# A change to a kernel

A Trainium2 kernel in raw Bass. Each change is traced through the code before it is run; then its result is given, and at the end why.

## The inputs

From the reference program:

~~~python
D_MODEL = 1024
BATCH = 1
SEQ = 512
DEPTH = 1
CHUNK = 64
Q_BLOCK = 128
HEAD_DIM = 64
H_FOX = 8
H_CHK = 8
W_FOX = H_FOX * HEAD_DIM
W_CHK = H_CHK * HEAD_DIM
LEFT_CHUNKS = 8
MAX_REL = 128
N_REL = 2 * MAX_REL + 1
N_BRANCH = 2
D_FF = 4 * D_MODEL
EPS = 1e-6
NEG = -1e30
N_IN = 3 * W_FOX + H_FOX + 3 * W_CHK + N_BRANCH * D_MODEL
SPLITS = tuple(np.cumsum([W_FOX, W_FOX, W_FOX, H_FOX, W_CHK, W_CHK, W_CHK]).tolist())
DEPTH_2 = 2
N_EVEN = (DEPTH_2 + 1) // 2
N_ODD = DEPTH_2 // 2
DN_ALPHA = (2.0 * DEPTH_2) ** 0.25
DN_BETA = (8.0 * DEPTH_2) ** -0.25
LN_EPS = 1e-5
RMS_EPS = 1e-6
GLA_HEADS = 4
GLA_DK = 64
GLA_DV = 128
GLA_GATE_RANK = 16
GLA_TAU = 16.0
GLA_QK = GLA_HEADS * GLA_DK
GLA_V = GLA_HEADS * GLA_DV
GLA_SPLITS = (GLA_QK, GLA_QK, GLA_V, GLA_V, GLA_GATE_RANK)
GLA_IN = sum(GLA_SPLITS)
GLA_OFFSETS = tuple(int(o) for o in np.cumsum(GLA_SPLITS)[:-1])
RW_HEADS = 8
RW_N = 64
RW_W = RW_HEADS * RW_N
RW_DECAY_RANK = 64
RW_A_RANK = 64
RW_GATE_RANK = 160
def setup_inputs(seed=0):
    out = dict(first_inputs(seed))
    for name, value in second_inputs(seed + 1).items():
        if name != "x":
            out[name + "_2"] = value
    return out
def setup_inputs(seed=0):
    import zlib
    import numpy as np
    out = dict(_drawn_inputs(seed))
    spreads = {}
    factors = {'norm1': 7.732,
     'norm2': 3.188,
     'gla_gate_b_2': 7.721,
     'gla_norm_g_2': 8.0,
     'rwkv_w2_2': 2.979,
     'rwkv_a0_2': 8.0,
     'rwkv_k_k_2': 8.0,
     'rwkv_k_a_2': 8.0,
     'rwkv_r_k_2': 3.261,
     'rwkv_ln_g_2': 8.0,
     'rwkv_ln_b_2': 8.0,
     'mla_q_norm_g_2': 8.0,
     'mla_w_q_b_2': 3.131,
     'mla_kv_norm_g_2': 8.0}
    for name, (base, spread) in spreads.items():
        noise = np.random.default_rng([zlib.crc32(name.encode()), seed]).standard_normal(out[name].shape)
        drawn = base * np.exp(spread * noise) if base else spread * noise
        out[name] = __import__('jax').numpy.asarray(drawn.astype(out[name].dtype))
    for name, factor in factors.items():
        out[name] = (out[name] * factor).astype(out[name].dtype)
    return out
~~~

## The kernel

This version passes the check below. Parts that the changes do not touch are left out, as marked.

~~~python
import math
from contextlib import ExitStack
import numpy as np
import concourse.bass as bass
from concourse import mybir
F32 = mybir.dt.float32
F32R = mybir.dt.float32r
BF16 = mybir.dt.bfloat16
I32 = mybir.dt.int32
ACT = mybir.ActivationFunctionType
ALU = mybir.AluOpType
AX = mybir.AxisListType
P = 128
T = 512
D = 1024
KD = D // P
# ... lines 17 to 24 left out
DN_ALPHA = 4.0 ** 0.25
GLA_IN, RW_IN = 1552, 1824
MAX_REL = 128
class Signal:
    def __init__(self, sem):
        self.sem, self.base = sem, 0
    def at(self, n):
        return self.sem, n + self.base
class Chain:
    def __init__(self, eng, signal, before=0):
        self.eng, self.counter, self.before, self.n = eng, signal, before, 0
# ... lines 36 to 39 left out
class Core:
    def __init__(self, nc, ctx):
        self.nc, self.ctx, self.counters, self.stage_no = nc, ctx, {}, 0
    def sb(self, ctx, name, shape, dtype=F32, side="left"):
# ... lines 44 to 48 left out
    def sig(self, name):
        if name not in self.counters:
            self.counters[name] = Signal(self.ctx.enter_context(self.nc.semaphore(name)))
        return self.counters[name]
# ... lines 53 to 56 left out
def spread(ap, count, axis=1):
# ... lines 58 to 63 left out
def constants_stage(core, A):
    nc, ctx = core.nc, core.ctx
    core.x = core.sb(ctx, "x", [P, KD, T])
    core.ident = core.sb(ctx, "ident", [P, P])
    core.ident16 = core.sb(ctx, "ident16", [P, P], BF16)
    core.ones = core.sb(ctx, "ones", [P, P])
    core.mean_ones = core.sb(ctx, "mean_ones", [P, P])
    core.head_ones = core.sb(ctx, "head_ones", [P, P])
    core.head_ident = core.sb(ctx, "head_ident", [P, HD])
    core.causal_mask = core.sb(ctx, "causal_mask", [P, P], BF16)
    core.chunk_mask = core.sb(ctx, "chunk_mask", [P, P], BF16)
    core.tri = core.sb(ctx, "tri", [P, 3, P])
    core.in_chunk = core.sb(ctx, "in_chunk", [P, CPT, HD])
    core.scan_keep = core.sb(ctx, "scan_keep", [P, T])
    core.pick_pair_head = core.sb(ctx, "pick_pair_head", [P, 4, P])
# ... lines 79 to 89 left out
    places, at = [], 0
    for name, src in vectors:
# ... lines 92 to 97 left out
    core.vec = core.sb(ctx, "vec", [P, row_tiles * P])
    core.v = {name: core.vec[:, at:at + n] for name, _, at, n in places}
    with ExitStack() as c:
# ... lines 101 to 173 left out
        def _(e):
            e.wait_ge(*turned.at(1))
            e.activation(core.vec[:, :], bank[0][:, 0:row_tiles * P], ACT.Copy).then_inc(copied.sem, 1)
            for k in range(KD):
                e.wait_ge(*turned.at(k + 2))
                e.activation(core.x[:, k, :], bank[(k + 1) % 2][:, :], ACT.Copy).then_inc(copied.sem, 1)
    core.ended(**COUNT_FROM)
    core.ended(loaded_x=16, loaded_rows=16 * len(places), masks=core.n_masks, rows_zero=1,
               turned=KD + 1, copied=KD + 1)
def activations(core, ctx):
    core.AH = core.sb(ctx, "act_hi", [P, KD, T], F32R)
    core.AL = core.sb(ctx, "act_lo", [P, KD, T], F32R)
class Span:
    def __init__(self, signal, n):
        self.sem, self.before = signal.sem, signal.base
        signal.base += n
    def at(self, n):
        return self.sem, n + self.before
class Part:
    def __init__(self, g, kt, tiles, pieces):
        self.g, self.kt, self.tiles, self.pieces, self.n = g, kt, tiles, pieces, kt * tiles * P
        assert self.n <= KD * P
class Weights:
    LOADS = 3
    def __init__(self, core, ctx):
        self.parts, self.arrivals, self.issued = [], [0] * self.LOADS, 0
        self.raw = [core.sb(ctx, f"w32_{n}", [P, KD * P]) for n in range(self.LOADS)]
        self.landed = [core.sig(f"w_landed{n}") for n in range(self.LOADS)]
        self.hi, self.lo, self.used = core.sig("w_hi_ready"), core.sig("w_lo_ready"), core.sig("w_used")
# ... lines 203 to 208 left out
    def load(self, e, g):
        part, slot = self.parts[g], g % self.LOADS
        if g >= self.LOADS:
            e.wait_ge(*self.lo.at(g - self.LOADS + 1))
        for k0, kt, at, width, src in part.pieces:
            t, col = divmod(at, P)
            first = t * part.kt * P
# ... lines 216 to 222 left out
class Job:
    def __init__(self, weights, name, tiles, kt, pieces, group=1):
        self.name, self.tiles, self.kt, self.group = name, tiles, kt, group
        self.parts = [weights.add(kt, min(group, tiles - u), pieces(u)) for u in range(0, tiles, group)]
    def bind(self, operand, ready, epilogue):
        self.operand, self.ready, self.epilogue = operand, ready, epilogue
# ... lines 229 to 232 left out
HALVES = (slice(0, T // 2), slice(T // 2, T))
EDGE = 4
class Sub:
    def __init__(self, job, u, cols, starts_part, ends_part, group=1):
        self.job, self.u, self.cols, self.starts_part, self.ends_part = job, u, cols, starts_part, ends_part
        self.part, self.t, self.group = job.parts[u // job.group], u % job.group, group
class Gemm:
    SLOTS, BANKS = 5, 6
    def __init__(self, core, ctx, jobs, norms=(), first_parts=SLOTS):
        self.core, self.ctx, self.weights, self.jobs, self.early = core, ctx, core.weights, jobs, first_parts
        self.w_hi = [core.sb(ctx, f"w_hi{r}", [P, KD * P], F32R) for r in range(self.SLOTS)]
        self.w_lo = [core.sb(ctx, f"w_lo{r}", [P, KD * P], F32R) for r in range(self.SLOTS)]
        self.first, self.end = jobs[0].parts[0].g, jobs[-1].parts[-1].g + 1
        self.subs = []
        tiles = [(j, u) for j in jobs for u in range(j.tiles)]
        starts = {j.name: next(n for n, tile in enumerate(tiles) if tile[0] is j) for j in jobs}
        starts["end"] = len(tiles)
        self.edges = {}
        n = 0
        while n < len(tiles):
            behind = next((name for name in norms if starts[name] == n + EDGE), None)
            ahead = next((name for name in norms if starts[name] == n), None)
            if behind or ahead:
                self.edges[behind or ahead, "tail" if behind else "head"] = len(self.subs)
                for h in range(2):
                    for i in range(EDGE):
                        group = 1 if behind else (EDGE, 2)[h] if i == 0 else 0 if i < (EDGE, 2)[h] else 1
                        self.subs.append(Sub(*tiles[n + i], HALVES[h], h == 0, h == 1, group))
                n += EDGE
            else:
                j, u = tiles[n]
                self.subs.append(Sub(j, u, WHOLE, u % j.group == 0, u % j.group == j.group - 1 or u == j.tiles - 1))
                n += 1
        self.bank = [core.ps(ctx, f"acc{r}", [P, T]) for r in range(self.BANKS)]
        partial, made, made_act, acts, dves, found = 0, 0, 0, 0, 0, {}
        for n, s in enumerate(self.subs):
            s.n, s.acc = n, self.bank[n % self.BANKS][:, s.cols]
            found[s.job, s.u, s.cols.start, s.cols.stop] = s
            s.partner = found.get((s.job, s.u - 1, s.cols.start, s.cols.stop))
            if s.ends_part:
                s.part.ended_by = n
            else:
                partial += 1
                s.partial = partial
            epilogue = s.job.epilogue
            made += epilogue.DVE_STEPS[s.u % 2]
            made_act += epilogue.ACT_STEPS
            acts, dves = acts + epilogue.ACT_TAKES[s.u % 2], dves + epilogue.DVE_TAKES[s.u % 2]
            s.made, s.made_act, s.acts, s.dves = made, made_act, acts, dves
        self.partial = Span(core.sig("g_partial"), partial)
        self.act, self.dve = Span(core.sig("g_act"), acts), Span(core.sig("g_dve"), dves)
        self.made, self.made_act = Span(core.sig("g_made_dve"), made), Span(core.sig("g_made_act"), made_act)
# ... lines 285 to 306 left out
    def split_high(self, e, part):
# ... lines 308 to 311 left out
        e.activation(self.w_hi[self.slot(part)][:, 0:part.n], w.raw[part.g % w.LOADS][:, 0:part.n], ACT.Copy)\
         .then_inc(w.hi.sem, 1)
    def split_low(self, e, part):
        w = self.weights
        e.wait_ge(*w.hi.at(part.g + 1))
        e.tensor_tensor(self.w_lo[self.slot(part)][:, 0:part.n], w.raw[part.g % w.LOADS][:, 0:part.n],
                        self.w_hi[self.slot(part)][:, 0:part.n].bitcast(F32), ALU.subtract).then_inc(w.lo.sem, 1)
    def multiply(self, e, group, between):
        w = self.weights
        kt = group[0].job.kt
        for k in range(kt):
            between(group[0].n + len(group) * k / kt, group[0].n + len(group) * (k + 1) / kt)
            for s in group:
                j, slot = s.job, self.slot(s.part)
                if k == 0:
# ... lines 327 to 329 left out
                    if s.starts_part:
                        e.wait_ge(*w.lo.at(s.part.g + 1))
                j.ready(e, s, k)
                hi, lo = (x[:, s.cols] for x in j.operand(s, k))
# ... lines 334 to 339 left out
    def run(self, *hooks):
# ... lines 341 to 386 left out
def always(e, s, k):
# ... lines 388 to 394 left out
class Keep(Epilogue):
    DVE_TAKES = (0, 0)
    def __init__(self, dst, func=None):
        self.dst, self.func = dst, func or ACT.Copy
# ... lines 399 to 407 left out
class KeepShifted(Epilogue):
    DVE_STEPS = (1, 1)
    def __init__(self, dst, share, diff):
        self.dst, self.share, self.diff = dst, share, diff
    def emptied(self, g, s):
        return g.act_of(s)
    def scalar(self, e, g, s):
        e.wait_ge(*g.finished(s))
        e.activation(self.dst(s.u), s.acc, ACT.Copy).then_inc(g.act.sem, 1)
    def vector(self, e, g, s):
        x, diff = self.dst(s.u), self.diff[:, s.n % 2, :]
        e.wait_ge(*g.act_of(s))
        g.dve_through(e, s.n - 2)
        e.tensor_scalar(diff[:, 0:1], x[:, 0:1], -1.0, None, ALU.mult)
        e.tensor_tensor(diff[:, 1:T], x[:, 0:T - 1], x[:, 1:T], ALU.subtract).then_inc(g.made.sem, 1)
        e.wait_ge(*g.made.at(s.made))
        e.scalar_tensor_tensor(out=x, in0=diff, scalar=self.share[:, s.u:s.u + 1], in1=x, op0=ALU.mult, op1=ALU.add)\
# ... lines 425 to 437 stand in the diff
    DVE_STEPS, ACT_STEPS = (1, 1), 1
    def __init__(self, r, y, high, low):
        self.r, self.y, self.high, self.low = r, y, high, low
    def emptied(self, g, s):
        return g.made_act.at(s.made_act)
    def scalar(self, e, g, s):
        r = self.r[:, s.n % 2, s.cols]
# ... lines 445 to 448 left out
        e.activation(self.high(s.u)[:, s.cols], r, ACT.Square).then_inc(g.act.sem, 1)
    def vector(self, e, g, s):
# ... lines 451 to 456 left out
        e.tensor_tensor(self.low(s.u)[:, s.cols], y, self.high(s.u)[:, s.cols].bitcast(F32), ALU.subtract)\
         .then_inc(g.dve.sem, 1)
class SiluTimes(Epilogue):
    DVE_STEPS, DVE_TAKES = (0, 1), (0, 1)
    def __init__(self, gate, y, high, low):
        self.gate, self.y, self.high, self.low = gate, y, high, low
    def emptied(self, g, s):
        return g.made.at(s.made) if s.u % 2 else g.act_of(s)
    def scalar(self, e, g, s):
# ... lines 466 to 470 left out
        else:
            e.wait_ge(*g.made.at(s.made))
            e.activation(self.high(i)[:, s.cols], self.y[:, i % 2, s.cols], ACT.Copy).then_inc(g.act.sem, 1)
# ... lines 474 to 485 left out
class GatedSum(Epilogue):
    DVE_STEPS, ACT_TAKES = (0, 2), (0, 1)
    def __init__(self, gates, y, high, low):
        self.gates, self.y, self.high, self.low = gates, y, high, low
    def emptied(self, g, s):
        return g.made.at(s.made - 1) if s.u % 2 else g.dve_of(s)
    def scalar(self, e, g, s):
        if s.u % 2:
            e.wait_ge(*g.made.at(s.made))
            e.activation(self.high(s.u // 2), self.gates[:, s.u // 2, :], ACT.Copy).then_inc(g.act.sem, 1)
    def vector(self, e, g, s):
        i = s.u // 2
        first, second, y = self.gates[:, i, :], self.gates[:, i + KD, :], self.y[:, i % 2, :]
        e.wait_ge(*g.finished(s))
        if s.u % 2 == 0:
            e.tensor_tensor(first, first, s.acc, ALU.mult).then_inc(g.dve.sem, 1)
# ... lines 502 to 506 left out
        e.tensor_tensor(first, first, y, ALU.add).then_inc(g.made.sem, 1)
        e.wait_ge(*g.act_of(s))
        e.tensor_tensor(self.low(i), first, self.high(i).bitcast(F32), ALU.subtract).then_inc(g.dve.sem, 1)
class Lead:
    def __init__(self, core, src, high, low, after=(-1,) * KD):
        self.src, self.high, self.low, self.after = src, high, low, after
        self.hi, self.lo = Span(core.sig("lead_hi"), len(after)), Span(core.sig("lead_lo"), len(after))
    def scalar_after(self, e, n):
        for k, after in enumerate(self.after):
            if after == n:
                e.activation(self.high(k), self.src(k), ACT.Copy).then_inc(self.hi.sem, 1)
    def vector_after(self, e, n):
        for k, after in enumerate(self.after):
            if after == n:
                e.wait_ge(*self.hi.at(k + 1))
                e.tensor_tensor(self.low(k), self.src(k), self.high(k).bitcast(F32), ALU.subtract)\
                 .then_inc(self.lo.sem, 1)
    def tensor(self, e, a, b):
        return
    def gpsimd(self, e):
        return
    def wait(self, e, k):
        e.wait_ge(*self.lo.at(k + 1))
class Square:
# ... lines 531 to 542 stand in the diff
        self.quarter = self.width // 4
        self.squared, self.summed = Span(core.sig("norm_squared"), len(squares)), Span(core.sig("norm_summed"), len(squares))
        self.levelled, self.inverted = Span(core.sig("norm_level"), H), Span(core.sig("norm_var"), H)
        self.early = H == 2 and any(q.cols == WHOLE for q in squares)
# ... lines 547 to 553 stand in the diff
        place = 0
        for i, q in enumerate(squares):
            q.n, width = i, q.cols.stop - q.cols.start
            place = -(-place // width) * width
            q.at = place % self.RING
            place += width
            over = [p for p in squares[:i] if p.at < q.at + width and q.at < p.at + p.cols.stop - p.cols.start]
            q.over = over[-1] if over else None
            q.both = H == 2 and q.cols == WHOLE
        for q in squares:
            together = [p.n for p in squares if (p.both, p.cols) == (q.both, q.cols)]
            q.opens, q.closes = q.n == together[0], q.n == together[-1]
        self.first_of = [min(q.n for q in squares if q.h == h) for h in range(H)]
        self.last_of = [max(q.n for q in squares if q.h == h) for h in range(H)]
# ... lines 568 to 571 left out
    def sums_of(self, h):
        bank, at = (self.core.stat_bank[h], T // 2) if self.H == 2 else (self.core.stat_bank[1], 0)
        return bank[:, at:at + self.quarter]
    def root_of(self, h):
        return self.core.stat_bank[h][:, 0:self.width]
    def early_sums(self):
        return self.core.stat_bank[0][:, T // 2 + P:T // 2 + 2 * P]
    def out(self, h, k):
        if self.in_place:
            return self.src(k)[:, self.spans[h]]
        return self.core.norm_y[:, (h * self.n + k) % 4, 0:self.width]
    def lo_at(self, h, k):
        i = (h * self.n + k) // 2 + 1
        return self.lo_pool.at(i) if k % 2 else self.lo.at(i)
    def take_sum(self, e, q):
# ... lines 587 to 589 left out
        squares = self.squares_of(q)
        for t in range(4):
            rows = slice(32 * t, 32 * t + 32)
            if q.both:
                src = squares.rearrange("p (h t q) -> p h t q", h=2, t=4)[:, :, t, :]
                out = self.early_sums()[rows, :].rearrange("p (h q) -> p h q", h=2)
            else:
                src = squares[:, t * self.quarter:(t + 1) * self.quarter]
# ... lines 598 to 600 left out
    def spread_root(self, e, h):
# ... lines 602 to 605 left out
        last.then_inc(self.spread.sem, 1)
    def tensor(self, e, a, b):
        for h in range(self.H):
            for q in self.squares:
                if q.h == h and a <= q.before < b:
                    self.take_sum(e, q)
            if a <= self.root_before[h] < b:
                self.spread_root(e, h)
    def wait(self, e, s, k):
        for h, reader in enumerate(self.readers):
            if s.n == reader:
                e.wait_ge(*self.lo_at(h, k))
    def level(self, e, h):
        e.wait_ge(*self.summed.at(self.last_of[h] + 1))
        sums, level, at = self.sums_of(h), self.stat_of(h, 0), h * self.quarter
        if self.early:
            e.tensor_scalar(level, self.early_sums()[:, at:at + self.quarter], self.eps * self.features, None,
                            ALU.add).then_inc(self.added.sem, 1)
            e.wait_ge(*self.added.at(h + 1))
            e.tensor_tensor(level, level, sums, ALU.add).then_inc(self.levelled.sem, 1)
        else:
            e.tensor_scalar(level, sums, 1.0 / self.features, self.eps, ALU.mult, ALU.add).then_inc(self.levelled.sem, 1)
        e.wait_ge(*self.levelled.at(h + 1))
        e.reciprocal(self.stat_of(h, 1), self.stat_of(h, 0)).then_inc(self.inverted.sem, 1)
# ... lines 630 to 648 stand in the diff
        for h in range(self.H):
# ... lines 650 to 662 stand in the diff
        return self.ready(q.k, q.h) if self.ready else None
# ... lines 664 to 670 stand in the diff
                    if q.over:
                        e.wait_ge(*self.summed.at(q.over.n + 1))
                    elif self.free:
                        e.wait_ge(*self.free)
                    e.activation(self.squares_of(q), self.src(q.k)[:, q.cols], ACT.Square).then_inc(self.squared.sem, 1)
            if n == self.level_after[h]:
# ... lines 677 to 706 stand in the diff
        for k in range(1, EDGE):
            e.wait_ge(*self.ready(k, 1))
            if k > 1:
                e.wait_ge(*self.totalled.at(k - 1))
# ... lines 711 to 728 stand in the diff
            e.wait_ge(*self.centred.at((q.h + 1) * self.n))
        super().take_sum(e, q)
    def begin(self, e, h, n):
        if n == self.centre_after[h]:
            e.wait_ge(*self.meant.at(h + 1))
            for k in range(self.n):
                x = self.src(k)[:, HALVES[h]]
# ... lines 736 to 742 stand in the diff
            return core.sb(ctx, name, shape)
        at += math.prod(shape[1:]) * 4
# ... lines 745 to 752 stand in the diff
def operand_of(high, low, at=0):
    return lambda s, k: (high[:, at + k, :], low[:, at + k, :])
def behind(core, gemm, name, before, **kinds):
    tail = gemm.edges[name, "tail"]
    head = gemm.edges.get((name, "head"), len(gemm.subs))
    a, b = tail + EDGE - 1, tail + 2 * EDGE - 1
    found = dict(ready=lambda k, h: before.epilogue.there(gemm, gemm.sub_of(before, k, h)), readers=(head, head + EDGE))
    if name != "end":
        found |= dict(high=tile_of(core.AH), low=tile_of(core.AL))
    return tail, head, a, b, found | kinds
def rms_between(core, g, name, before, g_vec, in_place):
# ... lines 764 to 779 stand in the diff
PAIRS = OCT // 2
S_SLOTS, P_SLOTS = 3, 4
WINDOW = 2 * P
def wide_operands(core, ctx):
    return [core.sb(ctx, s, [P, 2, QUAD, T]) for s in ("q_now", "k_now")]
def attention_stage(core, iterations, q, k, v, out, scale, mask=None, near=None, rope=None, placed=None):
    nc = core.nc
    all_links = PAIRS
    wide = rope or placed
    with ExitStack() as c:
        if wide:
            qs, ks = placed or wide_operands(core, c)
# ... lines 792 to 954 left out
        def _(e):
            def stage_q(it, quad):
                e.wait_ge(*scored.at(it * UNITS + (16 * quad - 16)))
                if wide:
                    for j in range(2):
                        last = e.activation(qs[0:HD, quad, j:QUAD:2, :], q(it * 2 + quad)[HD * j:HD * j + HD], ACT.Copy,
                                            scale=scale)
# ... lines 962 to 981 left out
            def copy_v(it, r):
                e.wait_ge(*v_turned.at(it * PAIRS + (r + 1)))
                e.activation(v_tok[:, r // 2, r % 2, :, :], flip[:, :, :], ACT.Copy).then_inc(v_ready.sem, 1)
# ... lines 985 to 1007 left out
def forget_stage(core, fa, forget_bias, qs, ks):
    nc, H = core.nc, 8
    with ExitStack() as c:
# ... lines 1011 to 1018 left out
        spread, kept, own, act_own = core.sig("f_spread"), core.sig("f_kept"), core.sig("f_chain"), core.sig("f_act_chain")
# ... lines 1020 to 1048 left out
        def _(e):
            e.wait_ge(*mag_ready.at(1))
            Chain(e, act_own).link(e.activation(mag[:, :], mag[:, :], ACT.Exp, scale=-1.0))
            e.activation(soft[:, :], mag[:, :], ACT.Ln, bias=1.0).then_inc(soft_ready.sem, 1)
            for h in range(H):
                e.wait_ge(*spread.at(h + 1))
                e.activation(ks[HD:wide, h // QUAD, h % QUAD, :], bank[h % 2][HD:wide, :], ACT.Copy).then_inc(kept.sem, 1)
        @block.tensor
        def _(e):
            e.wait_ge(*picked.at(3))
            e.wait_ge(*cum_ready.at(1))
            for h in range(H):
                if h >= 2:
                    e.wait_ge(*kept.at(h - 1))
                e.matmul(bank[h % 2][0:wide, :], pick[:, h, :], cum[:, :], start=True, stop=True).then_inc(spread.sem, 1)
    core.ended(f_loaded=16, f_picked=4, f_soft_ready=1, f_abs_ready=1, f_cum_ready=1, f_spread=H, f_kept=H,
               f_chain=core.n_chain, f_act_chain=1)
EXTENDED = MAX_REL * 2 + 1 + P - 1
def relative_stage(core, rel_bias, scratch, mask, near, qs, ks):
    nc, H, last = core.nc, 8, 2 * MAX_REL
# ... lines 1069 to 1101 left out
    core.ended(rel_loaded=16, rel_extended=1, rel_stored=16, rel_windows=32, rel_differences=1)
class Results:
    def __init__(self, signal, names):
        self.counter, self.names = signal, list(names)
        self.index = {name: n + 1 for n, name in enumerate(self.names)}
        assert len(self.index) == len(self.names)
        self.marked = 0
# ... lines 1109 to 1112 left out
    def at(self, name, it=0, ahead=0):
        return self.counter.at(it * len(self.names) + (ahead * len(self.names) + self.index[name]))
# ... lines 1115 to 1117 left out
def gla_stage(core, A, gla, glr, o):
    nc = core.nc
    H, pairs = range(GLA_HEADS), range(2)
# ... lines 1121 to 1133 left out
    with ExitStack() as c:
# ... lines 1135 to 1162 left out
        def _(e):
# ... lines 1164 to 1215 left out
            e.wait_ge(*act.at("root"))
# ... lines 1217 to 1319 left out
    core.ended(gla_loaded=16, gla_dve=len(dve_names), gla_act=len(act_names), gla_pe=len(pe_names),
               gla_pool=len(pool_names))
RW_DECAY, RW_GN_EPS = 0.6065306597126334, 64e-5
def rwkv_prepare_stage(core, A, rw, decay, rate, gate):
# ... lines 1324 to 1328 left out
    with ExitStack() as c:
# ... lines 1330 to 1332 left out
        low = core.sb(c, "low_rank", [P, 3, T])
# ... lines 1334 to 1380 left out
    core.ended(rwp_loaded=64, rwp_zeroed=4, rwp_dve=len(dve_names), rwp_act=len(act_names), rwp_pe=len(pe_names))
def rwkv_chunks_stage(core, rw, decay, rate, o, o_at, G, F):
    nc = core.nc
    J, PAIRS4 = range(2), 4
# ... lines 1385 to 1405 left out
    with ExitStack() as c:
# ... lines 1407 to 1470 left out
        def _(e):
# ... lines 1472 to 1499 left out
            def pair(it, more):
# ... lines 1501 to 1529 left out
                for n, power in enumerate((2, 4, 8)):
                    for j in J:
# ... lines 1532 to 1538 left out
                        x_ready = dve.at(f"X{power // 2}{j}" , it)
# ... lines 1540 to 1690 left out
        def _(e):
# ... lines 1692 to 1702 left out
            def root(it, ahead):
# ... lines 1704 to 1749 left out
    core.ended(rw_made_v=PAIRS4)
def rwkv_states_stage(core, y, q, bonus, gate, G, S, g, b):
    nc = core.nc
    J, PAIRS4, HALVES = range(2), 4, range(2)
# ... lines 1754 to 1759 left out
    with ExitStack() as c:
        squares = core.sb(c, "rws_squares", [P, PAIRS4, T])
# ... lines 1762 to 1764 left out
        stat_bank = core.ps(c, "rws_stat_bank", [P, T])
# ... lines 1766 to 1771 left out
        def _(e):
# ... lines 1773 to 1799 left out
            e.wait_ge(*act.at("root"))
# ... lines 1801 to 1803 left out
        def _(e):
# ... lines 1805 to 1820 left out
            for p in pairs:
                e.wait_ge(*pe.at(f"root{p}"))
# ... lines 1823 to 1837 left out
    core.ended(rws_dve=len(dve_names), rws_pe=len(pe_names), rws_act=PAIRS4 + 1)
def output_stage(core, src, out):
    nc = core.nc
    with ExitStack() as c:
# ... lines 1842 to 1857 left out
        def _(e):
            for n, (t, h) in enumerate(halves):
# ... lines 1860 to 1862 left out
                e.activation(rows[:, t % 2, h * T:(h + 1) * T], bank[n % 4][:, :], ACT.Copy).then_inc(copied.sem, 1)
# ... lines 1864 to 1871 left out
    core.ended(out_turned=2 * NT, out_copied=2 * NT, out_stored=16 * NT)
# ... lines 1873 to 1938 left out
    core.ended(rope_loaded=32, rope_built=3, rope_swapped=5, rope_table=2, rope_dve=len(dve_names))
def one_tile(x, at=0):
    return lambda n: x[:, bass.ds(n + at, 1), :].rearrange("p o t -> p (o t)")
def two_tiles(x, at=0):
# ... lines 1943 to 1945 left out
def plan(core, A):
# ... lines 1947 to 1949 left out
    def add(name, tiles, kt, pieces, group=1):
# ... lines 1951 to 1959 left out
    for c in range(4):
        add(f"up{c}", KD, KD, columns(A["w_up"][0], c * KD * P, KD))
        add(f"down{c}", KD, KD, columns(A["w_down"][0][c * KD * P:(c + 1) * KD * P], 0, KD))
# ... lines 1963 to 1971 left out
    def heads(view, kt, first, width, group=1):
        each = P // width
        return lambda u: [(0, kt, t * P + i * width, width, view[:, :, (u + t) * each + i, first:first + width])
                          for t in range(group) for i in range(each)]
    for layer, mixed in enumerate(("even_w_out_2", "mla_w_out_2")):
        add(f"mix{layer}", KD, KD, columns(A[mixed][0], 0, KD))
        up, down = A["ffn_w_gate_up_2"][layer], A["ffn_w_down_2"][layer]
        for c, (first, n) in enumerate(CHUNKS):
            add(f"up{layer}{c}", 2 * n, KD,
                lambda u, first=first, up=up: columns(up, u % 2 * FFN2 + (first + u // 2) * P, KD)(0))
            add(f"down{layer}{c}", KD, n, columns(down[first * P:(first + n) * P], 0, n))
        if layer == 0:
            add("kv", 2, KD, columns(odd, MLA_Q, KD))
            add("k_pe", 1, KD, lambda u: [(0, KD, i * ROPE, ROPE, odd_k[:, :, MLA_Q + MLA_KV:]) for i in range(4)])
            add("q", 6, KD, columns(odd, 0, KD))
            add("kn", KD, 2, heads(kv_b, 2, 0, HD, 4), group=4)
            add("v", KD, 2, heads(kv_b, 2, HD, HD, 4), group=4)
            add("qn", KD, 6, heads(q_b, 6, 0, HD))
            add("qr", 4, 6, heads(q_b, 6, HD, ROPE))
# ... lines 1991 to 1997 stand in the diff
    squares = [Square(k, HALVES[h], h, -1, h) for h in range(2) for k in range(KD)]
    norm = Norm(core, tile_of(core.x), KD, squares, tile_of(core.AH), tile_of(core.AL), in_place=False,
                g=core.v["norm1"], eps=1e-6, root=(0, 2), readers=(0, EDGE))
    g.run(norm)
# ... lines 2002 to 2008 stand in the diff
    lead = Lead(core, tile_of(o), tile_of(hid_hi), tile_of(hid_lo), [2 * k - 1 for k in range(KD)])
    def branch_ready(e, s, k):
        if s.u < 2:
            lead.wait(e, 4 * s.u + k)
    def hidden_ready(up):
        def ready(e, s, k):
            if s.n == g.start_of(s.job):
                e.wait_ge(*g.dve_of(g.last_sub(up, k)))
        return ready
# ... lines 2018 to 2020 left out
    J["gates"].bind(act, always, Keep(tile_of(wide), ACT.Sigmoid))
    J["branch"].bind(lambda s, k: (hid_hi[:, 4 * (s.u % 2) + k, :], hid_lo[:, 4 * (s.u % 2) + k, :]), branch_ready,
                     GatedSum(wide, y, tile_of(core.AH), tile_of(core.AL)))
    J["mix"].bind(act, mixed_ready, Residual(core))
    for c in range(4):
        J[f"up{c}"].bind(act, lambda e, s, k: norm2.wait(e, s, k), ReluSquared(r, y, tile_of(hid_hi), tile_of(hid_lo)))
        J[f"down{c}"].bind(operand_of(hid_hi, hid_lo), hidden_ready(J[f"up{c}"]), Residual(core))
    J["gla"].bind(act, lambda e, s, k: final.wait(e, s, k), Keep(tile_of(wide)))
    J["glr"].bind(act, always, Keep(tile_of(wide, 12)))
    names = ["gates", "branch", "mix"] + [f"{s}{c}" for c in range(4) for s in ("up", "down")] + ["gla", "glr"]
# ... lines 2031 to 2033 left out
    g.run(lead, norm2, final)
    core.stage_no += 1
def rwkv_products(core, ctx, rw):
    J = core.jobs
    diff = core.sb(ctx, "shift_diff", [P, 2, T])
    lead = Lead(core, tile_of(core.x), tile_of(core.AH), tile_of(core.AL))
    act = operand_of(core.AH, core.AL)
    def ready(e, s, k):
        if s.n == 0:
            lead.wait(e, k)
    J["rw"].bind(act, ready, KeepShifted(tile_of(rw), core.v["mu"], diff))
    J["rw_tail"].bind(act, always, KeepShifted(tile_of(rw, 14), core.v["mu_tail"], diff))
    Gemm(core, ctx, [J["rw"], J["rw_tail"]], first_parts=1).run(lead)
    core.stage_no += 1
class SwigluFfn:
    def __init__(self, core, ctx, layer, o, hid_hi, hid_lo):
        J = core.jobs
        self.core, self.layer = core, layer
        r, y = (core.sb(ctx, f"tmp_{s}", [P, 2, T]) for s in "ry")
        act = operand_of(core.AH, core.AL)
        self.lead = Lead(core, tile_of(o), tile_of(core.AH), tile_of(core.AL))
        self.names = [f"mix{layer}"]
        J[f"mix{layer}"].bind(act, self.mix_ready, Residual(core, DN_ALPHA))
        for c in range(len(CHUNKS)):
            up, down = f"up{layer}{c}", f"down{layer}{c}"
# ... lines 2059 to 2065 stand in the diff
    def hidden_ready(self, up):
        def ready(e, s, k):
            if s.n == self.g.start_of(s.job):
                e.wait_ge(*self.g.dve_of(self.g.last_sub(up, 2 * k + 1)))
        return ready
    def norms(self, g, behind_ffn):
        J, layer = self.core.jobs, self.layer
        self.g = g
        self.first_norm = ln_between(self.core, g, f"up{layer}0", J[f"mix{layer}"], layer, 0)
        self.second_norm = ln_between(self.core, g, behind_ffn, J[self.names[-1]], layer, 1)
def even_out_to_mla(core, ctx, o, kn_v, hid_at, qn, qn_at, qr, k_pe):
    J = core.jobs
    norm_space(core, ctx)
    hid_hi, hid_lo = (core.alias(f"hid_{s}", [P, KD, T], F32R, hid_at + n * KD * T * 4) for n, s in enumerate(("hi", "lo")))
    kv_hi, kv_lo = (core.alias(f"kv_{s}", [P, 2, T], F32R, qn_at + n * 2 * T * 4) for n, s in enumerate(("hi", "lo")))
    ffn = SwigluFfn(core, ctx, 0, o, hid_hi, hid_lo)
    act = operand_of(core.AH, core.AL)
    def normed(e, s, k):
        ffn.second_norm.wait(e, s, k)
    for name, at, dst in (("kv", 6, o), ("k_pe", 0, k_pe), ("q", 0, o)):
        J[name].bind(act, normed, Keep(tile_of(dst, at)))
    for name, at in (("kn", 0), ("v", KD)):
        J[name].bind(operand_of(kv_hi, kv_lo), lambda e, s, k: kv_norm.wait(e, s, k), Keep(tile_of(kn_v, at)))
    for name, dst in (("qn", qn), ("qr", qr)):
        J[name].bind(act, lambda e, s, k: q_norm.wait(e, s, k), Keep(tile_of(dst)))
    names = ffn.names + ["kv", "k_pe", "q", "kn", "v", "qn", "qr"]
    g = Gemm(core, ctx, [J[name] for name in names], norms=("up00", "kv"), first_parts=1)
    ffn.norms(g, "kv")
# ... lines 2094 to 2107 stand in the diff
    hid_hi, hid_lo = (core.sb(ctx, f"hid_{s}", [P, KD, T], F32R) for s in ("hi", "lo"))
    ffn = SwigluFfn(core, ctx, 1, o, hid_hi, hid_lo)
    g = Gemm(core, ctx, [core.jobs[name] for name in ffn.names], norms=("up10", "end"), first_parts=1)
    ffn.norms(g, "end")
    g.run(ffn.lead, ffn.first_norm, ffn.second_norm)
    core.stage_no += 1
def first_block(core, A, scratch):
    with ExitStack() as c:
        o, o_at = core.sb(c, "o", [P, 2 * 4, T]), core.nc.sbuf_base - 2 * 4 * T * 4
        activations(core, c)
        with ExitStack() as a:
            qkv_chk = core.sb(a, "qkv_chk", [P, 12, T])
            with ExitStack() as f:
# ... lines 2121 to 2125 left out
                attention(core, qkv, o, 0, mask=core.causal_mask, placed=(qs, ks))
            with ExitStack() as f:
# ... lines 2128 to 2130 left out
                attention(core, qkv_chk, o, 4, near=near, placed=(qs, ks))
        core.wide = core.sb(core.free_wide, "wide", [P, 2 * KD, T], side="right")
        with ExitStack() as p:
            mix_and_ffn(core, p, o, o_at, core.wide)
# ... lines 2135 to 2171 left out
        core = Core(nc, ctx)
        scratch = nc.dram_tensor("rel_scratch", (8, EXTENDED), F32, kind="Internal").ap()
        core.weights, core.jobs, core.free_wide = Weights(core, ctx), {}, ExitStack()
# ... lines 2175 to 2195 left out
~~~

## The check

Each version is built for the chip and then run in the instruction-level simulator with its race detector on. The run must end, and the outputs must be finite and agree with the reference within bounds. A version can fail by a data race, a semaphore race, a deadlock, NaN or inf, wrong values, a read of memory that it has not written, or a refusal by the build. The simulator fills memory that was never written with NaN and refuses most reads of bytes that still belong to an earlier tile.

## Change 1, to the kernel above

~~~diff
--- before.py
+++ after.py
@@ -425,13 +425,14 @@
          .then_inc(g.dve.sem, 1)
 class Residual(Epilogue):
     ACT_TAKES = (0, 0)
-    def __init__(self, core, alpha=1.0):
-        self.x, self.alpha = core.x, alpha
+    def __init__(self, core, alpha=1.0, x_ready=always):
+        self.x, self.alpha, self.x_ready = core.x, alpha, x_ready
     def scalar(self, e, g, s):
         return
     def vector(self, e, g, s):
         x = self.x[:, s.u, s.cols]
         e.wait_ge(*g.finished(s))
+        self.x_ready(e, s, 0)
         e.scalar_tensor_tensor(out=x, in0=x, scalar=self.alpha, in1=s.acc, op0=ALU.mult, op1=ALU.add)\
          .then_inc(g.dve.sem, 1)
 class ReluSquared(Epilogue):
@@ -531,12 +532,13 @@
     def __init__(self, k, cols, h, after, before):
         self.k, self.cols, self.h, self.after, self.before = k, cols, h, after, before
 class Norm:
-    RING = T * 2
+    RING, LATE_SQUARES = T * 4, False
     def __init__(self, core, src, n, squares, high=None, low=None, in_place=True, g=None, b=None, eps=0.0, features=D,
                  spans=HALVES, level=(-1, -1), root=(0, 0), scale=(-1, -1), ready=None, readers=(), lane=0, free=None, free_bank=None):
         self.core, self.src, self.n, self.high, self.low, self.in_place = core, src, n, high, low, in_place
         self.g, self.b, self.eps, self.features, self.spans, self.ready = g, b, eps, features, spans, ready
-        self.squares, self.level_after, self.root_before, self.scale_after = squares, level, root, scale
+        self.squares, self.level_after, self.root_before = squares, level, root
+        self.scale_after = [[(after, 0, n)] if isinstance(after, int) else after for after in scale]
         self.readers, self.lane, self.free, self.free_bank = readers, lane, free, free_bank
         self.H = H = len(spans)
         self.width = spans[0].stop - spans[0].start
@@ -547,7 +549,6 @@
         self.added = Span(core.sig("norm_added"), H * self.early)
         self.rooted, self.spread = Span(core.sig("norm_rooted"), H), Span(core.sig("norm_spread"), H)
         self.scaled = Span(core.sig("norm_scaled"), H * n)
-        self.placed = Span(core.sig("norm_placed"), (b is not None) * H * n)
         split, odd = high is not None, n // 2
         self.hi, self.lo = Span(core.sig("norm_hi"), split * H * n), Span(core.sig("norm_lo"), split * H * (n - odd))
         self.lo_pool = Span(core.sig("norm_lo_pool"), split * H * odd)
@@ -630,19 +631,12 @@
     def scale(self, e, h, k):
         n = h * self.n + k
         x, root = self.src(k)[:, self.spans[h]], self.root_of(h)
-        if self.b is not None:
-            ins = e.tensor_tensor(x, x, root, ALU.mult)
-        else:
-            if not self.in_place and n >= 4:
-                e.wait_ge(*self.lo_at(*divmod(n - 4, self.n)))
-            ins = e.scalar_tensor_tensor(out=self.out(h, k), in0=x, scalar=self.g[:, k:k + 1], in1=root, op0=ALU.mult,
-                                         op1=ALU.mult)
-        ins.then_inc(self.scaled.sem, 1)
+        if not self.in_place and n >= 4:
+            e.wait_ge(*self.lo_at(*divmod(n - 4, self.n)))
+        e.scalar_tensor_tensor(out=self.out(h, k), in0=x, scalar=self.g[:, k:k + 1], in1=root, op0=ALU.mult,
+                               op1=ALU.mult).then_inc(self.scaled.sem, 1)
     def part_low(self, e, h, k, lo):
-        n = h * self.n + k + 1
-        e.wait_ge(*self.hi.at(n))
-        if self.b is not None:
-            e.wait_ge(*self.placed.at(n))
+        e.wait_ge(*self.hi.at(h * self.n + k + 1))
         e.tensor_tensor(self.low(k)[:, self.spans[h]], self.out(h, k), self.high(k)[:, self.spans[h]].bitcast(F32),
                         ALU.subtract).then_inc(lo.sem, 1)
     def vector_after(self, e, n):
@@ -650,13 +644,14 @@
             self.begin(e, h, n)
             if n == self.level_after[h]:
                 self.level(e, h)
-            if n == self.scale_after[h]:
-                e.wait_ge(*self.spread.at(h + 1))
-                for k in range(self.n + 2):
-                    if k < self.n:
-                        self.scale(e, h, k)
-                    if k >= 2 and k % 2 == 0 and self.high is not None:
-                        self.part_low(e, h, k - 2, self.lo)
+            for after, first, end in self.scale_after[h]:
+                if n == after:
+                    e.wait_ge(*self.spread.at(h + 1))
+                    for k in range(first, end + 2):
+                        if k < end:
+                            self.scale(e, h, k)
+                        if k >= first + 2 and k % 2 == 0 and self.high is not None:
+                            self.part_low(e, h, k - 2, self.lo)
     def begin(self, e, h, n):
         return
     def square_ready(self, q):
@@ -664,7 +659,7 @@
     def scalar_after(self, e, n):
         for h in range(self.H):
             for q in self.squares:
-                if q.h == h and q.after == n:
+                if q.after == n and (q.h == h if self.LATE_SQUARES else h == 0):
                     ready = self.square_ready(q)
                     if ready:
                         e.wait_ge(*ready)
@@ -677,30 +672,25 @@
                 e.wait_ge(*self.inverted.at(h + 1))
                 e.activation(self.stat_of(h, 2), self.stat_of(h, 1), ACT.Sqrt, scale=self.features if self.early else 1.0)\
                  .then_inc(self.rooted.sem, 1)
-            if n == self.scale_after[h]:
-                for k in range(self.n):
-                    self.part_high(e, h, k)
+            for after, first, end in self.scale_after[h]:
+                if n == after:
+                    for k in range(first, end):
+                        self.part_high(e, h, k)
     def part_high(self, e, h, k):
         e.wait_ge(*self.scaled.at(h * self.n + k + 1))
-        if self.b is None:
-            e.activation(self.high(k)[:, self.spans[h]], self.out(h, k), ACT.Copy).then_inc(self.hi.sem, 1)
-            return
-        x = self.src(k)[:, self.spans[h]]
-        affine = dict(scale=self.g[:, k:k + 1], bias=self.b[:, k:k + 1])
-        if self.high is not None:
-            e.activation(self.high(k)[:, self.spans[h]], x, ACT.Identity, **affine).then_inc(self.hi.sem, 1)
-        e.activation(x, x, ACT.Identity, **affine).then_inc(self.placed.sem, 1)
+        e.activation(self.high(k)[:, self.spans[h]], self.out(h, k), ACT.Copy).then_inc(self.hi.sem, 1)
     def gpsimd(self, e):
         for h in range(self.H):
             for k in range(1, self.n if self.high is not None else 0, 2):
                 self.part_low(e, h, k, self.lo_pool)
 class LayerNorm(Norm):
+    LATE_SQUARES = True
     def __init__(self, core, mean=(0, 0), centre=(-1, -1), **kinds):
         n = KD
         super().__init__(core, lambda k: core.x[:, k, :], n, **kinds)
         self.mean_before, self.centre_after = mean, centre
-        self.totals = [EDGE - 1 + EDGE, EDGE - 1 + 2 * EDGE]
-        self.totalled = Span(core.sig("norm_total"), self.totals[1])
+        self.totals = [EDGE - 1 + EDGE - 1, EDGE - 1 + 2 * (EDGE - 1)]
+        self.totalled, self.placed = Span(core.sig("norm_total"), self.totals[1]), Span(core.sig("norm_placed"), 2 * n)
         self.meant, self.centred = Span(core.sig("norm_mean"), 2), Span(core.sig("norm_centred"), 2 * n)
     def gpsimd(self, e):
         total = self.core.norm_total
@@ -711,18 +701,45 @@
             e.tensor_tensor(total[:, :], self.src(0) if k == 1 else total[:, :], self.src(k), ALU.add)\
              .then_inc(self.totalled.sem, 1)
         for h, span in enumerate(HALVES):
-            for i in range(EDGE):
+            for i in range(EDGE - 1):
                 e.wait_ge(*self.ready(EDGE + i, h))
-                e.wait_ge(*self.totalled.at(EDGE - 1 + h * EDGE + i))
+                e.wait_ge(*self.totalled.at(EDGE - 1 + h * (EDGE - 1) + i))
                 e.tensor_tensor(total[:, span], total[:, span], self.src(EDGE + i)[:, span], ALU.add)\
                  .then_inc(self.totalled.sem, 1)
-        super().gpsimd(e)
+        if self.high is not None:
+            for h in range(2):
+                for n, k in enumerate((1, 3, 5, 7, 0, 2, 4, 6)):
+                    x = self.src(k)[:, HALVES[h]]
+                    e.wait_ge(*(self.hi if k % 2 else self.lo).at(h * self.n + k + 1 if k % 2 else h * EDGE + k // 2 + 1))
+                    e.tensor_scalar(x, x, self.b[:, k:k + 1], None, ALU.add).then_inc(self.placed.sem, 1)
+                    if k % 2:
+                        e.wait_ge(*self.placed.at(h * self.n + n + 1))
+                        self.part_low(e, h, k, self.lo_pool)
+    def part_high(self, e, h, k):
+        x = self.src(k)[:, HALVES[h]]
+        e.wait_ge(*self.scaled.at(h * self.n + k + 1))
+        if self.high is None:
+            e.activation(x, x, ACT.Identity, bias=self.b[:, k:k + 1]).then_inc(self.placed.sem, 1)
+        else:
+            e.activation(self.high(k)[:, HALVES[h]], x, ACT.Identity, bias=self.b[:, k:k + 1]).then_inc(self.hi.sem, 1)
+    def part_low(self, e, h, k, lo):
+        if lo is self.lo_pool:
+            return super().part_low(e, h, k, lo)
+        e.wait_ge(*self.hi.at(h * self.n + k + 1))
+        e.scalar_tensor_tensor(out=self.low(k)[:, HALVES[h]], in0=self.src(k)[:, HALVES[h]], scalar=self.b[:, k:k + 1],
+                               in1=self.high(k)[:, HALVES[h]].bitcast(F32), op0=ALU.add, op1=ALU.subtract)\
+         .then_inc(lo.sem, 1)
+    def wait_placed(self, e):
+        e.wait_ge(*self.placed.at(2 * self.n))
     def tensor(self, e, a, b):
         for h, span in enumerate(HALVES):
             if a <= self.mean_before[h] < b:
+                out = self.core.stat_bank[h][:, 0:T // 2]
                 e.wait_ge(*self.totalled.at(self.totals[h]))
-                e.matmul(self.core.stat_bank[h][:, 0:T // 2], self.core.mean_ones[:, :], self.core.norm_total[:, span],
-                         start=True, stop=True).then_inc(self.meant.sem, 1)
+                e.matmul(out, self.core.mean_ones[:, :], self.core.norm_total[:, span], start=True, stop=False)
+                e.wait_ge(*self.ready(self.n - 1, h))
+                e.matmul(out, self.core.mean_ones[:, :], self.src(self.n - 1)[:, span], start=False, stop=True)\
+                 .then_inc(self.meant.sem, 1)
         super().tensor(e, a, b)
     def take_sum(self, e, q):
         if q.k == 0:
@@ -736,7 +753,7 @@
                 e.tensor_tensor(x, x, self.core.stat_bank[h][:, 0:T // 2], ALU.subtract).then_inc(self.centred.sem, 1)
     def square_ready(self, q):
         return self.centred.at(q.h * self.n + q.k + 1)
-def norm_space(core, ctx, at=None):
+def norm_space(core, ctx, layer_norms=True, at=None):
     def buffer(name, shape):
         nonlocal at
         if at is None:
@@ -745,8 +762,10 @@
         return core.alias(name, shape, F32, at - math.prod(shape[1:]) * 4)
     core.norm_squares = buffer("norm_squares", [P, Norm.RING])
     core.norm_stat = buffer("norm_stat", [P, 2, 3, P])
-    core.norm_total = buffer("norm_total", [P, T])
-    core.norm_y = buffer("norm_y", [P, 4, T // 2])
+    if layer_norms:
+        core.norm_total = buffer("norm_total", [P, T])
+    else:
+        core.norm_y = buffer("norm_y", [P, 4, T // 2])
     core.stat_bank = [core.ps(ctx, f"norm_bank{n}", [P, T]) for n in range(2)]
 def tile_of(x, at=0):
     return lambda k: x[:, at + k, :]
@@ -764,16 +783,16 @@
     tail, head, a, b, kinds = behind(core, g, name, before, g=g_vec, in_place=in_place, eps=1e-6)
     squares = [Square(k, WHOLE, 0, tail - EDGE + k, tail - EDGE + k + 1.5) for k in range(EDGE)]
     for h, first in enumerate((tail, tail + EDGE)):
-        squares += [Square(EDGE + i, HALVES[h], h, first + i, first + i + 1.5) for i in range(EDGE)]
-    return Norm(core, lambda k: core.x[:, k, :], KD, squares, level=(a, b), root=(a + 2.75, head + 2.5),
-                scale=(b - 1, b), **kinds)
+        squares += [Square(EDGE + i, HALVES[h], h, first + i, first + i + (1.5 if first + i < b else 2.5)) for i in range(EDGE)]
+    return Norm(core, lambda k: core.x[:, k, :], KD, squares, level=(a, b), root=(a + 2.75, head + 3.5),
+                scale=([(b - 1, 0, 4), (b, 4, KD)], b), **kinds)
 def ln_between(core, g, name, before, layer, half):
     tail, head, a, b, kinds = behind(core, g, name, before, g=core.v[f"ln_g{layer}{half}"],
                                      b=core.v[f"ln_b{layer}{half}"], eps=1e-5)
-    squares = [Square(k, HALVES[0], 0, a, a + 3.25) for k in range(KD)]
-    squares += [Square(k, HALVES[1], 1, b, head + 3) for k in range(KD)]
+    squares = [Square(k, HALVES[0], 0, a, a + 2.75) for k in range(KD)]
+    squares += [Square(k, HALVES[1], 1, b, head + 2.75) for k in range(KD)]
     return LayerNorm(core, squares=squares, mean=(a + 1.5, head + 0.5), centre=(a, b), level=(a + 1, b),
-                     root=(a + 4.5, head + 4), scale=(b, b), **kinds)
+                     root=(a + 4.25, head + 4), scale=([(b - 1, 0, 4), (b, 4, KD)], b), **kinds)
 QUAD = 4
 OCT = 2 * QUAD
 UNITS = OCT * NT
@@ -1991,7 +2010,7 @@
 CHUNKS = [(0, 6), (6, 8), (14, 8)]
 def first_products(core, ctx, fa, qkv, qkv_chk):
     jobs = [core.jobs[name] for name in ("fa", "fox", "chk")]
-    norm_space(core, ctx)
+    norm_space(core, ctx, False)
     for job, dst in zip(jobs, (fa, qkv, qkv_chk)):
         job.bind(operand_of(core.AH, core.AL), lambda e, s, k: norm.wait(e, s, k), Keep(tile_of(dst)))
     g = Gemm(core, ctx, jobs, norms=("fa",))
@@ -2002,7 +2021,7 @@
     core.stage_no += 1
 def mix_and_ffn(core, ctx, o, o_at, wide):
     J = core.jobs
-    norm_space(core, ctx, o_at)
+    norm_space(core, ctx, False, o_at)
     hid_hi, hid_lo = (core.sb(ctx, f"hid_{s}", [P, KD, T], F32R) for s in ("hi", "lo"))
     r, y = (core.sb(ctx, f"tmp_{s}", [P, 2, T]) for s in "ry")
     act = operand_of(core.AH, core.AL)
@@ -2059,7 +2078,10 @@
             self.names += [up, down]
             J[up].bind(act, lambda e, s, k: self.first_norm.wait(e, s, k),
                        SiluTimes(r, y, tile_of(hid_hi), tile_of(hid_lo)))
-            J[down].bind(operand_of(hid_hi, hid_lo), self.hidden_ready(J[up]), Residual(core, 1.0 if c else DN_ALPHA))
+            J[down].bind(operand_of(hid_hi, hid_lo), self.hidden_ready(J[up]), Residual(core, 1.0 if c else DN_ALPHA, always if c else self.x_ready))
+    def x_ready(self, e, s, k):
+        if s.u == 0:
+            self.first_norm.wait_placed(e)
     def mix_ready(self, e, s, k):
         if s.u == 0:
             self.lead.wait(e, k)
@@ -2094,14 +2116,14 @@
     head, kn = g.edges["kv", "head"], g.start_of(J["kn"])
     kv_norm = Norm(core, tile_of(o, 6), 2, [Square(k, WHOLE, 0, head + 4 + k, head + 7) for k in range(2)],
                    tile_of(kv_hi), tile_of(kv_lo), g=core.v["kv_g"], eps=1e-6, features=MLA_KV, spans=(WHOLE,),
-                   level=(head + 6,), root=(head + 8.5,), scale=(head + 7,), readers=(kn,),
+                   level=(head + 6,), root=(head + 9,), scale=(head + 8,), readers=(kn,),
                    ready=lambda k, h: J["kv"].epilogue.there(g, g.sub_of(J["kv"], k, 1)))
     there = [g.last_sub(J["q"], k).n for k in range(6)]
     q_norm = Norm(core, tile_of(o), 6, [Square(k, WHOLE, 0, there[k], there[k] + 1.5) for k in range(6)],
                   tile_of(core.AH), tile_of(core.AL), g=core.v["q_g"], eps=1e-6, features=MLA_Q, spans=(WHOLE,),
                   level=(kn - 1,), root=(kn + 3,), scale=(kn + 2,), readers=(g.start_of(J["qn"]),), lane=1,
                   free=kv_norm.summed.at(2), free_bank=kv_norm.inverted.at(1), ready=lambda k, h: J["q"].epilogue.there(g, g.sub_of(J["q"], k, 1)))
-    g.run(ffn.lead, ffn.first_norm, ffn.second_norm, kv_norm, q_norm)
+    g.run(ffn.lead, ffn.first_norm, ffn.second_norm, q_norm, kv_norm)
     core.stage_no += 1
 def odd_out(core, ctx, o):
     norm_space(core, ctx)
~~~

### Trace

1. The hunks in order.
- `Residual` takes `x_ready`, called on the vector queue before x is updated.
- `Norm`: `RING` grows from 2T to 4T columns, `LATE_SQUARES` is added, and `scale_after` becomes lists of (after, first, end).
- The `placed` span leaves `Norm`; `scale` always multiplies by g; `part_low` loses its placed wait.
- `vector_after` and `scalar_after` run the scaling in pieces; squares of both halves are emitted in the h = 0 pass unless `LATE_SQUARES`.
- `LayerNorm`: totals shrink to 6 and 9, its gpsimd adds b, and it has its own `part_high` and `part_low`. The mean is two matmuls in `stat_bank[h]`.
- `norm_space` allocates `norm_total` or `norm_y`, not both.
- `rms_between` and `ln_between` get new positions; down0 gets `x_ready`.
- `kv_norm` moves to scale head+8 and root head+9, and the last `g.run` puts `q_norm` before `kv_norm`.

2. Totals. The k = 1..3 adds give counts 1..3. Half 0 waits at 3, 4, 5 and reaches 6. Half 1 waits at 3+3+i and reaches 9. `self.totals` is [3+3, 3+6] = [6, 9], which agrees. Tile 7 is absent from the total and enters by the second matmul, after `e.wait_ge(*self.ready(self.n - 1, h))`. Can another matmul clear bits between the pair? Both sit on one in-order queue with only waits between them. The second has `start=False` over the same columns, so it adds, as the Trainium skill's PSUM page states for set bits. Both operands are fp32. Centring of x[7] waits on `meant`, which the second matmul increments. Closed.

3. The LayerNorm bias. For k = 1, gpsimd waits `hi` (scalar has read x), adds b, waits its own `placed` at h*8+n+1, then subtracts high from placed x. The own-semaphore wait is what the GPSIMD page asks for. For k = 0, vector forms (x+b)-high and increments `lo`; gpsimd waits lo at h*4+k//2+1, which equals `lo_at`, and adds b only then. `placed` reaches 16, and down0's u = 0 waits for 16 before x is updated. With `high` None, scalar's `part_high` makes all 16 increments instead. Closed.

4. Can the LayerNorm positions block? With a = tail+3, b = tail+7 and head = tail+8, vector after b-1 waits `spread` at a+4.25 = b+0.25, inside tensor's sub b. That sub starts no part (`h == 0` starts parts) and needs nothing vector emits after b-1. At b, half 0's tiles 4..7 precede half 1's centring on vector and half 1's squares on scalar. Tensor in the head group reads half 0's lows, takes half 1's mean at head+0.5 and sums at head+2.75, then spreads at head+4, where the hook runs before the reader's wait. No cycle.

5. Pieces of `scale`. For (0, 4), k runs 0..5: scales 0..3, lows 0 and 2. For (4, 8), k runs 4..9: scales 4..7, lows 4 and 6. With `norm_y`, scale n = 4 waits low 0 and n = 6 waits low 2, both already issued; n = 5 and 7 wait on pool lows 1 and 3. Half 1's n = 10 waits low 6, issued at k = 8 of the previous piece. The last trip is in order.

6. The ring. It has 2048 columns. In `first_products`, squares 8..15 overwrite 0..7 and wait `summed` 1..8. All 16 are now emitted before the first root, but tensor takes the eight half-0 squares before `spread_root(0)`, so the scalar waits are met. In `rms_between`, four whole squares fill the ring and half squares 4..11 wait for sums 1..4. Sums are taken at tail+1.5 to tail+7.5, then head+1.5, in list order. Closed.

7. Space. With the alias on o, buffers are 8192+3072+4096 = 15360 of 16384 bytes. Where `norm_total` is used, 4096 is added and 4096 removed. `first_products` grows by 2048; its total cannot be formed from the printed lines. `norm_y` is present where `in_place=False` is printed, in `first_products`; the calls for `norm2` and `final` are left out.

8. The swapped hooks. Positions: kv has 2 tiles, k_pe 1, q 6. The head group covers kv0, kv1, k_pe, q0 in subs head..head+7. q1..q5 are head+8..head+12, and kn starts at head+13. Does order on shared semaphores survive? kv squares come at head+4 and head+5, q squares from head+7. kv sums are at head+7, q sums from head+8.5. kv levels at head+6, q at head+12. kv scales at head+8 and q at kn+2. On scalar, vector and tensor, the position decides, and kv comes first.

9. Is the same true on gpsimd? `def gpsimd(self, e)` has no position argument: each hook emits its whole gpsimd stream at once. So `run` can only place one hook's stream after another's. Lines 341 to 386 of `run` are left out; the hooks are passed as an ordered `*hooks`, and `LayerNorm.gpsimd` for the first and second norms relies on that order. Under it, `q_norm.gpsimd` now precedes `kv_norm.gpsimd`.

10. Following it. `q_norm.gpsimd` opens with k = 1: `part_low` does `e.wait_ge(*self.hi.at(h * self.n + k + 1))`, q's second `hi`. That comes from scalar's `part_high` after kn+2, which waits `scaled`. Vector scales after kn+2 and waits `spread`, which tensor issues at `root=(kn + 3,)`.

Tensor must first pass sub kn. There `kv_norm.wait` acts, since `readers=(kn,)`: k = 0 waits `lo`, from vector; k = 1 waits `lo_pool` at kv's only count. Its sole producer is `kv_norm.gpsimd`, queued behind q's blocked wait.

11. Can anything else release it? kv's `lo_pool` span lies below q's, so q's first increment would satisfy the number, but that increment sits behind the same q `hi` wait. Scalar after kn+2 needs `finished` for subs kn.., which tensor cannot end, and vector after kn+2 waits `spread`, which tensor issues only at kn+3. Gpsimd waits on scalar, scalar on vector, vector on tensor, tensor on gpsimd: a closed cycle, on every schedule. With the former order, kv's low went out first and kn could proceed.

12. Weighing. Steps 2 to 6 show no race or wrong index. The swap in step 8 is harmless on the positioned engines but forms a cycle through the pool queue in `even_out_to_mla`. The one reservation is the unseen emission loop in `run`. The forecast is that the build or run will stop in a deadlock at the start of kn.

Verdict before the run: it deadlocks (chance of passing: 10 in 100).

### Result

The version deadlocked.

~~~text
DeadlockException: Deadlock detected!
simulate(): machine quiescent with 68 timeline(s) still parked — deadlock:
  core 0 I-11665: parked on SemWait { wait: SyncWait { sync_type: semaphore, id: 104, ant_name: Some("w_lo_ready"), wait_mode: sem_ge_imm, wait_value: Some(240), wait_reg: None }, receive_overhead_ns: 0 }
  core 0 I-11869: parked on SemWait { wait: SyncWait { sync_type: semaphore, id: 139, ant_name: Some("norm_hi"), wait_mode: sem_ge_imm, wait_value: Some(84), wait_reg: None }, receive_overhead_ns: 35 }
  core 0 I-14749: parked on SemWait { wait: SyncWait { sync_type: semaphore, id: 141, ant_name: Some("norm_lo_pool"), wait_mode: sem_ge_imm, wait_value: Some(41), wait_reg: None }, receive_overhead_ns: 29 }
[cut]
~~~

## Trying a fix

Steps 9 to 11 found this. I-11869's `norm_hi` 84 is five norms' 80, kv's 2, then q's second; I-14749's `norm_lo_pool` 41 is 40 plus kv's sole count. I-11665's `w_lo_ready` 240 likely only follows. The printed `g.run` order must put `kv_norm` first.

~~~diff
--- before.py
+++ after.py
@@ -2124,5 +2124,5 @@
                   level=(kn - 1,), root=(kn + 3,), scale=(kn + 2,), readers=(g.start_of(J["qn"]),), lane=1,
                   free=kv_norm.summed.at(2), free_bank=kv_norm.inverted.at(1), ready=lambda k, h: J["q"].epilogue.there(g, g.sub_of(J["q"], k, 1)))
-    g.run(ffn.lead, ffn.first_norm, ffn.second_norm, q_norm, kv_norm)
+    g.run(ffn.lead, ffn.first_norm, ffn.second_norm, kv_norm, q_norm)
     core.stage_no += 1
 def odd_out(core, ctx, o):
~~~

With `kv_norm` first, the pool queue gives count 41 before it waits for `norm_hi` 84, so tensor can enter kn. At head+8 scalar handles kv's highs before q's square 1; they need the spread at head+9, while that square's sum comes only at head+9.5, so no new cycle forms. No count or allocation changes. The left-out loop in `run`, and a later fault hidden by the early stop, remain the risks. Chance of passing: 91 in 100.

The patched version passed the check.

The run confirms the cure: with `kv_norm` first, the Pool queue makes the low that tensor needs before it waits on `q_norm`, and no second fault showed; the patched version was not run on a chip. The patch reverses one line and gives up only that line's order; every other hunk of the change stays. The run did not test those hunks one by one, and it bears out the guess that the `w_lo_ready` wait only follows.

## Why change 1 failed

The rule comes from the code and the Trainium skill's PSUM page, which makes the GpSimdE queue strict FIFO: a wait must not stand ahead of the work that it indirectly needs. Before the change `kv_norm` stood ahead of `q_norm` in `g.run`, so its whole Pool stream went out first. A chip would hang too, as the order is in the program.

The trace in hindsight. The forecast was right, and steps 9 to 11 decided it.

One loose phrase is in step 6: "Sums are taken at tail+1.5 to tail+7.5", said after "sums 1..4". Sums 1 to 4 belong to the whole squares, at tail-2.5 to tail+0.5; the quoted range fits the first seven half squares, and head+1.5 the last. The conclusion there stands. Step 3 overstates the GPSIMD page: that page asks for a wait where a Pool instruction reads partitions that a different core wrote, while here both instructions cover the same 128 partitions, so each core reads what it wrote itself; the wait on `placed` orders the add of b before the subtraction.

Step 9 rested on `run`, left out; the two results bear out the Pool order. The patched version differs from the failing one only by the swap, so its pass shows that the space total of `first_products`, left open in step 7, fits, and it bears out the steps on totals, biases and ring as far as the simulator shows.

To carry over. When the order of hooks passed to a scheduler changes, check each engine's stream that is emitted whole, without positions: a wait in the part of that stream that now comes first must not need, directly or through other engines, work that the hook now behind it puts on the same stream.
